# A change to a kernel

A Trainium2 kernel in Tile. Each change is traced through the code before it is run; then its result is given, and at the end why.

## The inputs

From the reference program:

~~~python
D_MODEL = 1024
BATCH = 1
SEQ = 1024
DEPTH = 1
HEAD_DIM = 64
ATTN_HEADS = 8
RWKV_HEADS = 8
ATTN_WIDTH = ATTN_HEADS * HEAD_DIM
RWKV_WIDTH = RWKV_HEADS * HEAD_DIM
MIX_WIDTH = ATTN_WIDTH + RWKV_WIDTH
DECAY_LORA = 64
ICLR_LORA = 64
GATE_LORA = 128
RWKV_COLS = 3 * RWKV_WIDTH + DECAY_LORA + ICLR_LORA + GATE_LORA
IN_COLS = 3 * ATTN_WIDTH + RWKV_COLS
DILATED_PATTERNS = ((128, 1), (512, 4), (2048, 16))
ATTN_BLOCK = 128
D_FF = -(-8 * D_MODEL // (3 * 256)) * 256
NORM_EPS = 1e-6
LNX_EPS = 64e-5
kernel_name = 'hymba_dilated_attn_rwkv7_swiglu'
_first_inputs = setup_inputs
_narrow_inputs = setup_inputs
~~~

The reference program's inputs, by name, type and shape:

~~~text
x: float32 [1, 1024, 1024]
norm1_g: float32 [1, 1024]
w_in: float32 [1, 1024, 3328]
q_norm_g: float32 [1, 64]
k_norm_g: float32 [1, 64]
attn_out_g: float32 [1, 512]
rwkv_mu: float32 [1, 1792]
w0: float32 [1, 512]
w2: float32 [1, 64, 512]
a0: float32 [1, 512]
a2: float32 [1, 64, 512]
g2: float32 [1, 128, 512]
k_k: float32 [1, 512]
k_a: float32 [1, 512]
r_k: float32 [1, 8, 64]
lnx_g: float32 [1, 512]
lnx_b: float32 [1, 512]
w_out: float32 [1, 1024, 1024]
norm2_g: float32 [1, 1024]
w_gate: float32 [1, 1024, 2816]
w_up: float32 [1, 1024, 2816]
w_down: float32 [1, 2816, 1024]
~~~

## The kernel

This version passes the check below. Parts that the changes do not touch are left out, as marked.

~~~python
import math
from contextlib import ExitStack
import concourse.bass as bass
import concourse.tile as tile
from concourse import mybir
from concourse._compat import with_exitstack
F32 = mybir.dt.float32
F32R = mybir.dt.float32r
AF = mybir.ActivationFunctionType
ALU = mybir.AluOpType
AX = mybir.AxisListType
PSUM = bass.MemoryType.PSUM
DRAM = bass.MemoryType.DRAM
S = 1024
D = 1024
KT = 8
DFF = 2816
NFF = DFF // 128
HB = 512
LC = 64
NC8 = HB // LC
GS = 2
NW = 5
NLAST = 3
KAPPA = -0.5 * math.exp(-0.5)
V_MU, V_W0, V_A0, V_KK, V_KA, V_RK, V_QG, V_KG, NV = 0, 14, 18, 22, 26, 30, 34, 35, 36
C_ID, C_MASK, C_IND, C_SCAN, C_UINIT, NCST = 0, 128, 256, 258, 770, 1026
NFIX = C_MASK
LAG = {"PE": 200, "ACT": 145, "DVE": 140, "POOL": 65, "SP": 900}
OWN = {"PE": 0, "ACT": 100, "DVE": 130, "POOL": 95, "SP": 900}
def bc(ap, shape):
    return ap.broadcast_to(shape)
class Op:
    def __init__(self, eng, name, fn, a, k):
        self.eng, self.name, self.fn, self.a, self.k = eng, name, fn, a, k
class Lane:
    def __init__(self, kind, eng):
        self.kind, self.eng = kind, eng
    def __getattr__(self, name):
        fn = getattr(self.eng, name)
        return lambda *a, **k: Op(self.kind, name, fn, a, k)
class Wait:
    def __init__(self, *marks):
        self.marks = marks
class Mark:
    def __init__(self, mark):
        self.mark = mark
class Get:
    def __init__(self, kind="bank", n=None):
        self.kind, self.n = kind, n
class Free:
    def __init__(self, tag, kind="bank"):
        self.tag, self.kind = tag, kind
class Stream:
    def __init__(self, gen, rank):
        self.gen, self.rank, self.head, self.t, self.done, self.gift = gen, rank, None, 0.0, False, None
class Flow:
    def __init__(self):
        self.now, self.clk, self.marks, self.streams = 0.0, {}, {}, []
        self.slots, self.keys, self.count, self.shared = {}, {}, {}, set()
        self.free = {}
    def tile(self, pool, shape, dtype, name, tag=None, bufs=1):
        tag = tag or name
        t = pool.tile(shape, dtype, name=name, tag=tag, bufs=bufs)
        n = self.count.get((id(pool), tag), 0)
        self.count[id(pool), tag] = n + 1
        self.keys[t.tensor.name] = id(pool), tag, n % bufs
        return t
    def add(self, rank, gen):
        s = Stream(gen, rank)
        s.t = self.now
        self.streams.append(s)
        self.streams.sort(key=lambda s: s.rank)
        return s
    def scan(self, op):
        def size(ap):
            n = 1
            for d in ap.shape[1:]:
                n *= d
            return n
        args = [("out" if i == 0 else "in", v) for i, v in enumerate(op.a)] + list(op.k.items())
        aps = [(k, v) for k, v in args if hasattr(v, "tensor")]
        op.wr = [self.keys[v.tensor.name] for k, v in aps if k in ("out", "accum_out") and v.tensor.name in self.keys]
        op.rd = [self.keys[v.tensor.name] for k, v in aps if k not in ("out", "accum_out") and v.tensor.name in self.keys]
        op.wr += [k for k in op.rd if k[0] in self.shared]
        n = max(size(v) for k, v in aps)
        ptr = sum(hasattr(op.k.get(k), "tensor") for k in ("scale", "bias", "scalar", "scalar1"))
        if op.eng == "PE":
            if op.name == "transpose":
                op.cost = 110
            else:
                n, m, k = size(op.k["out"]), size(op.k["lhsT"]), op.k["lhsT"].shape[0]
                passes = 1 if op.k["lhsT"].dtype != F32 else 2 if max(m, k) <= 64 else 4
                op.cost = 0.4167 * max(n, m) * passes + 3
        elif op.eng == "SP":
            op.bytes = 4 * max(size(v) * v.shape[0] for k, v in aps)
        elif op.eng == "POOL":
            op.cost = (280 if op.k.get("op") == ALU.pow else 100) + 93 * ptr + n * (168 if op.k.get("op") == ALU.pow else
                                            {"tensor_tensor": 2.15, "tensor_copy": 3.4}.get(op.name, 1.1))
        elif op.eng == "ACT":
            op.cost = 95 + 0.83 * n + 93 * ptr + 91 * ("accum_out" in op.k)
        else:
            op.cost = 65 + 1.04 * n + 64 * ptr
    def advance(self, s):
        while s.head is None and not s.done:
            gift, s.gift = s.gift, None
            try:
                s.head = s.gen.send(gift)
            except StopIteration:
                s.done = True
            if isinstance(s.head, Mark):
                self.marks[s.head.mark] = s.t
                s.head = None
            elif isinstance(s.head, Free):
                self.free[s.head.kind][s.head.tag] = s.t
                s.head = None
            elif isinstance(s.head, Op):
                self.scan(s.head)
    def ready(self, s):
        op = s.head
        if isinstance(op, Wait):
            if any(m not in self.marks for m in op.marks):
                return None
            return max(self.marks[m] for m in op.marks)
        if isinstance(op, Get):
            t, n = sorted(self.free[op.kind].values()), op.n or 1
            return t[n - 1] if len(t) >= n else None
        r = self.clk.get(op.eng, 0.0)
        if op.eng == "SP":
            r = max(r, self.clk.get("queues", 0.0) - 3000)
        for keys, which in ((op.rd, 0), (op.wr, 0), (op.wr, 1)):
            for k in keys:
                if k in self.slots:
                    for e, t in self.slots[k][which].items():
                        if e != op.eng or (e == "SP" and (keys is op.rd or which)):
                            r = max(r, t + LAG[e] + (60 if op.eng == "PE" else 0))
                        elif keys is op.rd and which == 0:
                            r = max(r, t + OWN[e])
        return r
    def issue(self, s, r):
        op = s.head
        s.head = None
        if isinstance(op, Wait):
            return
        if isinstance(op, Get):
            free = self.free[op.kind]
            s.gift = sorted(free, key=free.get)[:op.n or 1]
            for tag in s.gift:
                del free[tag]
            if op.n is None:
                s.gift = s.gift[0]
            return
        start = max(r, self.now)
        if op.eng == "SP":
            self.clk["SP"] = start + 475
            end = max(start + 1125, self.clk.get("queues", 0.0)) + op.bytes / 360
            self.clk["queues"] = end
        else:
            self.clk[op.eng] = end = start + op.cost
        for keys, which in ((op.rd, 1), (op.wr, 0)):
            for k in keys:
                self.slots.setdefault(k, ({}, {}))[which][op.eng] = end
        s.t = end + (LAG["SP"] if op.eng == "SP" else 0)
        self.emit(op)
    def emit(self, op):
        op.fn(*op.a, **op.k)
    def run(self, until):
        while True:
            best = None
            for s in self.streams:
                self.advance(s)
            for s in self.streams:
                if s.done:
                    continue
                r = self.ready(s)
                if r is None:
                    continue
                if best is None or r < best[0]:
                    best = r, s
                    if r <= self.now:
                        break
            self.streams = [s for s in self.streams if not s.done]
            if all(s.done for s in until):
                return
            assert best, [(s.gen.__name__, s.head.marks) for s in self.streams if isinstance(s.head, Wait)]
            self.now = max(self.now, best[0])
            self.issue(best[1], best[0])
@with_exitstack
def hymba_kernel(ctx: ExitStack, tc: tile.TileContext, x, w_in, w2a2, g2, w_out, w_gate, w_up,
                 w_down, vecs, norm1_g, norm2_g, attn_out_g, lnx_g, lnx_b, cst, tab, out):
    nc = tc.nc
    ctx.enter_context(tc.manual_schedule())
    flow = Flow()
    ACT, DVE, POOL = Lane("ACT", nc.scalar), Lane("DVE", nc.vector), Lane("POOL", nc.gpsimd)
    PE, SP = Lane("PE", nc.tensor), Lane("SP", nc.sync)
    T = flow.tile
    const = ctx.enter_context(tc.tile_pool(name="const", bufs=1))
    psum = ctx.enter_context(tc.tile_pool(name="psum", bufs=1, space=PSUM))
    dram = ctx.enter_context(tc.tile_pool(name="dram", bufs=1, space=DRAM))
    flow.shared.add(id(psum))
    flow.free["bank"] = {f"bank{i}": 0.0 for i in range(4)}
    def bank(tag):
        return T(psum, [128, 512], F32, tag, bufs=2 if tag == "chain" else 1)
    cs = const.tile([128, NFIX], F32, name="cs")
    vc = const.tile([128, NV], F32, name="vc")
    ident = cs[:, C_ID:C_ID + 128]
    idb = const.tile([64, 64], mybir.dt.bfloat16, name="idb")
    nhalf = const.tile([128, 16], F32, name="nhalf")
    omm = const.tile([128, 14], F32, name="omm")
    w0h = const.tile([128, 8], F32, name="w0h")
    kah = const.tile([128, 8], F32, name="kah")
    indr = const.tile([128, 8], F32, name="indr")
    def col(i):
        return vc[:, i:i + 1]
    qk_d = [[dram.tile([512, S], F32, name=f"{n}{p}_d") for p in "hl"] for n in "qk"]
    rkv_d = dram.tile([1536, S], F32, name="rkv_d")
    v_d = dram.tile([S, 512], F32, name="v_d")
    mix_d = dram.tile([S, 512], F32, name="mix_d")
    def pow_rsqrt(o, i):
        return POOL.tensor_tensor(out=o, in0=i, in1=nhalf[:, 0:o.shape[1]], op=ALU.pow)
    def split(src, hi, lo, eng=DVE):
        yield ACT.activation(hi, src, AF.Copy)
        yield eng.tensor_tensor(out=lo, in0=src, in1=hi.bitcast(F32), op=ALU.subtract)
    def passes(hi_a, lo_a, hi_b, lo_b):
        return ((hi_a, hi_b), (hi_a, lo_b), (lo_a, hi_b))
    def transposes(ps, src, n=4):
        for j in range(n):
            yield PE.transpose(out=ps[:, j * 128:(j + 1) * 128], in_=src[:, j * 128:(j + 1) * 128], identity=ident)
    def transpose_split(src, hi, lo):
        for g in range(2):
            tag = yield Get()
            ps = bank(tag)
            yield from transposes(ps, src[:, 512 * g:512 * g + 512])
            n = 4 // len(hi[g])
            for j, (h, l) in enumerate(zip(hi[g], lo[g])):
                yield from split(ps[:, 128 * n * j:128 * n * j + 128 * n].rearrange("p (k t) -> p k t", k=n), h, l)
            yield Free(tag)
    def mm3(out, a, b, asl, bsl, ks=range(KT)):
        n, last = 0, 3 * len(ks) - 1
        for x_, y_ in passes(*a, *b):
            for k in ks:
                yield PE.matmul(out=out, lhsT=x_[:, k, asl], rhs=y_[:, k, bsl], start=(n == 0), stop=(n == last))
                n += 1
    def norm_T(pool, xt, xn, gbc, hi, lo, e):
        ss = T(pool, [128, 1], F32, f"nss{e}")
        yield ACT.activation(xn, xt, AF.Square, accum_out=ss)
        rs = T(pool, [128, 1], F32, f"nrs{e}")
        yield POOL.tensor_scalar(out=ss, in0=ss, scalar1=1.0 / D, scalar2=1e-6, op0=ALU.mult, op1=ALU.add)
        yield pow_rsqrt(rs, ss)
        yield DVE.scalar_tensor_tensor(out=xn, in0=xt, scalar=rs[:, 0:1], in1=gbc, op0=ALU.mult, op1=ALU.mult)
        yield from transpose_split(xn, hi, lo)
    px = tc.tile_pool(name="px", bufs=1)
    PX = px.__enter__()
    p1 = tc.tile_pool(name="p1", bufs=1)
    P1 = p1.__enter__()
    def inputs(h, q, n):
        if h:
            return [T(P1, [128, 4, HB], F32R, f"xn1{q}{n}")]
        if q == 0:
            return [T(PX, [128, 4, HB], F32R, f"xn0{n}", tag="x0", bufs=2)]
        return [T(PX, [128, 2, HB], F32R, f"xn1{n}{j}", tag="x1", bufs=4) for j in range(2)]
    xin = [[[inputs(h, q, n) for n in "hl"] for q in range(2)] for h in range(2)]
    tc.swap_default_side()
    pr = tc.tile_pool(name="pr", bufs=1)
    PR = pr.__enter__()
    tc.swap_default_side()
    pw = tc.tile_pool(name="pw", bufs=1)
    PW = pw.__enter__()
    rc = PR.tile([128, NCST - NFIX], F32, name="rc")
    smask = rc[:, 0:128]
    ind = rc[:, C_IND - NFIX:C_IND - NFIX + 2]
    w2a2s = PR.tile([128, 512], F32, name="w2a2s")
    g2s = PR.tile([128, 512], F32, name="g2s")
    wa = [T(PR, [128, HB], F32, f"wa{h}") for h in range(2)]
    gl = [T(PR, [128, HB], F32, f"gl{h}") for h in range(2)]
    Ssets = [[T(PR, [128, 128], F32, f"S{i}{p}") for p in range(2)] for i in range(2)]
    xts = {}
    def intake():
        gbc = T(PR, [128, D], F32, "gbc", tag="N")
        xts["g"] = gbc
        for i in range(8):
            tag, bufs = ([("M", 3)] * 3 + [("VS", 2)] * 2 + [("ra", 3)] * 3)[i]
            xts[i] = T(PR, [128, D], F32, "xt", tag=tag, bufs=bufs)
        for i in range(8):
            yield SP.dma_start(xts[i], x[i * 128:(i + 1) * 128, :])
            if i == 0:
                yield SP.dma_start(cs, cst[:, 0:NFIX])
                yield SP.dma_start(gbc, bc(norm1_g, [128, D]))
            yield Mark(("xin", i))
        yield SP.dma_start(vc, vecs)
        yield Mark("vecs")
        yield SP.dma_start(rc, cst[:, NFIX:NCST])
        yield SP.dma_start(w2a2s, w2a2)
        yield SP.dma_start(g2s, g2)
        yield Mark("constants")
    def prepare():
        yield POOL.memset(nhalf, -0.5)
        yield Wait("vecs")
        yield DVE.tensor_scalar(out=omm, in0=vc[:, V_MU:V_MU + 14], scalar1=-1.0, scalar2=1.0, op0=ALU.mult, op1=ALU.add)
        yield DVE.tensor_scalar(out=w0h, in0=vc[:, V_W0:V_W0 + 8], scalar1=0.5, scalar2=None, op0=ALU.mult)
        yield DVE.tensor_scalar(out=kah[:, 0:4], in0=vc[:, V_KA:V_KA + 4], scalar1=0.5, scalar2=None, op0=ALU.mult)
        yield DVE.tensor_scalar(out=kah[:, 4:8], in0=vc[:, V_KA:V_KA + 4], scalar1=-0.5, scalar2=1.0, op0=ALU.mult, op1=ALU.add)
        yield DVE.tensor_copy(idb, cs[0:64, C_ID:C_ID + 64])
        for p in Ssets:
            for s in p:
                yield POOL.memset(s, 0.0)
        yield Wait("constants")
        for b in range(4):
            yield DVE.tensor_scalar(out=indr[:, 2 * b:2 * b + 2], in0=ind, scalar1=col(V_RK + b), scalar2=None, op0=ALU.mult)
        yield Mark("prepared")
    def norms(e):
        for i in range(e, 8, 2):
            h, o = i // 4, 128 * (i % 4)
            xn = T(PR, [128, D], F32, "xn", tag=("kb", "kbT")[e], bufs=1 + e)
            yield Wait(("xin", i))
            yield from norm_T(PR, xts[i], xn, xts["g"], *[[[t[:, :, o:o + 128] for t in xin[h][q][n]] for q in range(2)] for n in range(2)], e)
            yield Mark(("x", i))
    w_in_v = w_in.rearrange("(k p) c -> p k c", p=128)
    blocks = ["wa", "gl"]
    for b in range(4):
        blocks += [("rkv", 4 + b), ("rkv", b), ("rkv", 8 + b)]
    for g in range(4):
        blocks += [("qk", 0, g), ("qk", 1, g), ("v", g)]
    def column(blk):
        if blk == "wa":
            return 1536 + 12 * 128
        if blk == "gl":
            return 1536 + 13 * 128
        if blk[0] == "rkv":
            return 1536 + blk[1] * 128
        if blk[0] == "qk":
            return 512 * blk[1] + 128 * blk[2]
        return 1024 + 128 * blk[1]
    weights, products = {}, {}
    turns = [(u, (0, 1)) for u in range(len(blocks) - NLAST)] + [(u, (h,)) for h in range(2) for u in range(len(blocks) - NLAST, len(blocks))]
    def load_in():
        for n, (u, hs) in enumerate(turns):
            c0 = column(blocks[u])
            for q in range(2):
                raw = T(PW, [128, 4, 128], F32, "inraw", bufs=2)
                yield SP.dma_start(raw, w_in_v[:, 4 * q:4 * q + 4, c0:c0 + 128])
                if 2 * n + q >= 3:
                    yield Wait(("inused", 2 * n + q - 3))
                hi = T(PW, [128, 4, 128], F32R, "inhi", bufs=3)
                lo = T(PW, [128, 4, 128], F32R, "inlo", bufs=3)
                yield from split(raw, hi, lo, POOL)
                weights["in", n, q] = hi, lo
                yield Mark(("inw", n, q))
    def load_weights(pool, srcs, name, rbufs=1, sbufs=2, eng=DVE):
        for u, src in enumerate(srcs):
            raw = T(pool, [128, KT, 128], F32, name + "raw", bufs=rbufs)
            yield SP.dma_start(raw, src)
            if u >= sbufs:
                yield Wait((name, u - sbufs, 1))
            hi = T(pool, [128, KT, 128], F32R, name + "hi", bufs=sbufs)
            lo = T(pool, [128, KT, 128], F32R, name + "lo", bufs=sbufs)
            yield from split(raw, hi, lo, eng)
            weights[name, u] = hi, lo
            yield Mark((name + "w", u))
    def inproj():
        users, m = {}, 0
        for n, (u, hs) in enumerate(turns):
            for q in range(2):
                yield Wait(("inw", n, q))
                for h in hs:
                    if q == 0:
                        mm = m % 2
                        yield Wait(*([("taken",) + users[mm]] if mm in users else []), *([("x", i) for i in range(4 * h, 4 * h + 4)] if u == 0 else []))
                        products[u, h] = bank(f"mm{mm}")
                        users[mm] = u, h
                        m += 1
                    i = 0
                    for a, b in passes(*weights["in", n, q], *xin[h][q]):
                        for k in range(4):
                            yield PE.matmul(out=products[u, h], lhsT=a[:, k, :], rhs=b[k * len(b) // 4][:, k % (4 // len(b)), :], start=(q == 0 and i == 0), stop=(q == 1 and i == 11))
                            i += 1
                    if q:
                        yield Mark(("in", u, h))
                yield Mark(("inused", 2 * n + q))
    lasts = {}
    def feed(h):
        for u, blk in enumerate(blocks):
            yield Wait(("in", u, h))
            ps = products[u, h]
            yield Wait("prepared", "constants")
            if blk in ("wa", "gl") or blk[0] == "rkv":
                c = 12 if blk == "wa" else 13 if blk == "gl" else blk[1]
                t = {"wa": wa, "gl": gl}[blk][h] if blk in ("wa", "gl") else T(PW, [128, HB], F32, f"stage{h}", bufs=2)
                yield ACT.activation(t, ps, AF.Copy, scale=omm[:, c:c + 1])
                yield DVE.scalar_tensor_tensor(out=t[:, 1:], in0=ps[:, 0:HB - 1], scalar=col(V_MU + c), in1=t[:, 1:],
                                               op0=ALU.mult, op1=ALU.add)
                if h == 0:
                    lasts[c] = T(PW, [128, 1], F32, "last", bufs=2)
                    yield DVE.tensor_scalar(out=lasts[c], in0=ps[:, HB - 1:HB], scalar1=col(V_MU + c), scalar2=None, op0=ALU.mult)
                    yield Mark(("last", c))
                yield Mark(("taken", u, h))
                if h == 1:
                    yield Wait(("last", c))
                    yield DVE.tensor_tensor(out=t[:, 0:1], in0=t[:, 0:1], in1=lasts[c], op=ALU.add)
                if blk == "wa":
                    yield ACT.activation(t[0:64, :], t[0:64, :], AF.Tanh)
                    yield Mark(("wa", h))
                elif blk == "gl":
                    yield ACT.activation(t, t, AF.Tanh, scale=0.5)
                    yield POOL.tensor_scalar(out=t, in0=t, scalar1=0.5, scalar2=0.5, op0=ALU.mult, op1=ALU.add)
                    yield Mark(("gl", h))
                else:
                    yield SP.dma_start(rkv_d[c * 128:(c + 1) * 128, h * HB:(h + 1) * HB], t)
                    yield Mark(("rkv", c, h))
            elif blk[0] == "qk":
                _, which, g = blk
                hs = slice(h * HB, (h + 1) * HB)
                sq = T(PW, [128, HB], F32, f"sqf{h}", tag=f"tmpf{h}")
                yield ACT.activation(sq, ps, AF.Square)
                qs = T(PW, [128, HB], F32, f"qs{h}", tag=f"stage{h}", bufs=2)
                yield ACT.activation(qs, ps, AF.Copy, scale=col((V_QG, V_KG)[which]))
                yield Mark(("taken", u, h))
                sm = T(PR, [128, 8], F32, f"smf{h}")
                yield from square_sums(sm, sq)
                yield DVE.tensor_scalar(out=sm, in0=sm, scalar1=1.0 / 64, scalar2=1e-6, op0=ALU.mult, op1=ALU.add)
                rs = T(PR, [128, 8], F32, f"rsf{h}")
                yield pow_rsqrt(rs, sm)
                if which == 0:
                    yield POOL.tensor_scalar(out=rs, in0=rs, scalar1=0.125, scalar2=None, op0=ALU.mult)
                ex = T(PW, [128, 8, 64], F32, f"exf{h}", tag=f"tmpf{h}")
                yield from head_spread(rs, ex)
                tag = yield Get()
                rb = bank(tag)
                yield from transposes(rb, ex.rearrange("p a b -> p (a b)"))
                yield DVE.tensor_tensor(out=qs, in0=qs, in1=rb, op=ALU.mult)
                yield Free(tag)
                qh = T(PW, [128, HB], F32R, f"qh{h}", tag=f"tmpf{h}")
                yield ACT.activation(qh, qs, AF.Copy)
                yield POOL.tensor_tensor(out=qs.bitcast(F32R), in0=qs, in1=qh.bitcast(F32), op=ALU.subtract)
                yield SP.dma_start(qk_d[which][0][128 * g:128 * g + 128, hs], qh.bitcast(F32))
                yield SP.dma_start(qk_d[which][1][128 * g:128 * g + 128, hs], qs)
                yield Mark(("qk", which, g, h))
            else:
                g = blk[1]
                vf = T(PW, [128, HB], F32, f"vf{h}", tag=f"stage{h}", bufs=2)
                yield ACT.activation(vf, ps, AF.Copy)
                yield Mark(("taken", u, h))
                tag = yield Get()
                pt = bank(tag)
                yield from transposes(pt, vf)
                vo = T(PW, [128, 4, 128], F32, f"vo{h}", tag=f"stage{h}", bufs=2)
                yield ACT.activation(vo, pt.rearrange("p (j d) -> p j d", j=4), AF.Copy)
                yield Free(tag)
                yield SP.dma_start(v_d[h * HB:(h + 1) * HB, 128 * g:128 * g + 128].rearrange("(j p) c -> p j c", p=128), vo)
                yield Mark(("v", g, h))
    def head_sums(ps, sq, ind=ind):
        for j in range(4):
            yield PE.matmul(out=ps[:, 2 * j:2 * j + 2], lhsT=sq[:, j * 128:(j + 1) * 128], rhs=ind, start=True, stop=True)
    def square_sums(sm, sq):
        tag = yield Get()
        ps = bank(tag)
        yield from transposes(ps, sq)
        yield DVE.tensor_reduce(out=sm, in_=ps.rearrange("p (a d) -> p a d", d=64), axis=AX.X, op=ALU.add)
        yield Free(tag)
    def head_spread(rs, ex):
        yield ACT.activation(ex, bc(rs.rearrange("p (a b) -> p a b", b=1), [128, 8, 64]), AF.Copy)
    uinit = rc[:, C_UINIT - NFIX:C_UINIT - NFIX + 256].rearrange("p (i t) -> p i t", i=8)
    units = {}
    ulist = [(0, 0), (1, 0), (0, 1), (2, 0), (1, 1), (3, 0), (2, 1), (3, 1)]
    def rt(name, shape, bufs=1, tag=None):
        return T(PR, shape, F32, name, tag=tag, bufs=bufs)
    def decays():
        for n in range(8):
            b, hf = ulist[n]
            if n == 0:
                yield Wait(("x", 7), ("x", 6), "prepared", "constants")
            else:
                yield Wait(("kb", n - 1))
            cu = rt("cu", [128, HB])
            ta = rt("ta", [128, HB])
            yield Wait(("wa", hf))
            tag = yield Get()
            zw = bank(tag)
            yield PE.matmul(out=zw, lhsT=w2a2s[0:64, b * 128:(b + 1) * 128], rhs=wa[hf][0:64, :], start=True, stop=True)
            yield ACT.activation(cu, zw, AF.Tanh, scale=0.5, bias=w0h[:, b:b + 1])
            yield POOL.tensor_scalar(out=cu, in0=cu, scalar1=KAPPA, scalar2=KAPPA, op0=ALU.mult, op1=ALU.add)
            za = bank(tag)
            yield PE.matmul(out=za, lhsT=w2a2s[64:128, b * 128:(b + 1) * 128], rhs=wa[hf][64:128, :], start=True, stop=True)
            yield ACT.activation(ta, za, AF.Tanh, scale=0.5, bias=w0h[:, 4 + b:5 + b])
            yield Free(tag)
            units[n] = u = {"ta": ta}
            yield Mark(("ta", n))
            sc = rc[:, C_SCAN - NFIX:C_SCAN - NFIX + HB]
            ccv = cu.rearrange("p (c l) -> p c l", c=NC8)
            yield DVE.tensor_tensor_scan(out=cu, data0=sc, data1=cu, initial=0.0, op0=ALU.mult, op1=ALU.add)
            u["E"] = E = rt("E", [128, NC8, LC + 1])
            yield ACT.activation(E[:, :, 1:LC + 1], ccv, AF.Exp)
            yield POOL.memset(E[:, :, 0:1], 1.0)
            u["Ei"] = Ei = rt("Ei", [128, HB])
            yield ACT.activation(Ei, cu, AF.Exp, scale=-1.0)
            yield Mark(("E", n))
    def keys():
        for n in range(8):
            b, hf = ulist[n]
            if n:
                yield Wait(("kb", n - 1), ("bonus", n - 1))
            else:
                yield Wait(("x", 7), ("x", 6), "prepared", "constants")
            rx, kx = [rt(nm, [128, HB]) for nm in ("rx", "kx")]
            for i, t in ((1, kx), (0, rx)):
                yield Wait(("rkv", 4 * i + b, hf))
                yield SP.dma_start(t, rkv_d[(4 * i + b) * 128:(4 * i + b + 1) * 128, hf * HB:(hf + 1) * HB])
            sq = rt("sq", [128, HB], tag="tmpprep")
            yield ACT.activation(sq, kx, AF.Square, scale=col(V_KK + b))
            sm = rt("sm", [128, 8])
            yield from square_sums(sm, sq)
            yield DVE.tensor_scalar(out=sm, in0=sm, scalar1=1e-24, scalar2=None, op0=ALU.max)
            rs = rt("rs", [128, 8])
            yield pow_rsqrt(rs, sm)
            yield Wait(("ta", n))
            u = units[n]
            ta = u["ta"]
            m = rt("m", [128, HB], tag="tmpprep")
            yield POOL.tensor_scalar(out=m, in0=ta, scalar1=kah[:, b:b + 1], scalar2=kah[:, 4 + b:5 + b], op0=ALU.mult, op1=ALU.add)
            k2 = rt("k2", [128, HB])
            yield DVE.tensor_tensor(out=k2, in0=kx, in1=m, op=ALU.mult)
            ex = rt("ex", [128, 8, 64], tag="tmpprep")
            yield from head_spread(rs, ex)
            tag = yield Get()
            rb = bank(tag)
            yield from transposes(rb, ex.rearrange("p a b -> p (a b)"))
            kkn = rt("kkn", [128, HB])
            yield DVE.scalar_tensor_tensor(out=kkn, in0=kx, scalar=col(V_KK + b), in1=rb, op0=ALU.mult, op1=ALU.mult)
            yield Free(tag)
            u.update(rx=rx, k2=k2, kkn=kkn)
            yield Mark(("keys", n))
    def scoring():
        for n in range(8):
            b, hf = ulist[n]
            yield Wait(("E", n), ("keys", n))
            u = units[n]
            E, Ei, rx, k2, kkn, ta = (u[k] for k in ("E", "Ei", "rx", "k2", "kkn", "ta"))
            Eiv = Ei.rearrange("p (c l) -> p c l", c=NC8)
            kknv = kkn.rearrange("p (c l) -> p c l", c=NC8)
            if n >= 3:
                yield Wait(("chain", n - 3))
            if n:
                yield Wait(("kbT", n - 1))
            ec = rt("ec", [128, NC8], bufs=3)
            ra = rt("ra", [128, NC8, 128], bufs=3)
            kb = rt("kb", [128, NC8, 128])
            yield DVE.tensor_tensor(out=ra[:, :, LC:], in0=kknv, in1=E[:, :, 0:LC], op=ALU.mult)
            yield DVE.scalar_tensor_tensor(out=kkn, in0=ta, scalar=1.0, in1=kkn, op0=ALU.add, op1=ALU.mult)
            yield DVE.tensor_tensor(out=ra[:, :, 0:LC], in0=rx.rearrange("p (c l) -> p c l", c=NC8), in1=E[:, :, 1:], op=ALU.mult)
            yield POOL.tensor_copy(ec, E[:, :, LC:LC + 1].rearrange("p c a -> p (c a)"))
            yield DVE.scalar_tensor_tensor(out=kb[:, :, LC:], in0=kknv, scalar=-0.5, in1=Eiv, op0=ALU.mult, op1=ALU.mult)
            yield DVE.tensor_tensor(out=kb[:, :, 0:LC], in0=k2.rearrange("p (c l) -> p c l", c=NC8), in1=Eiv, op=ALU.mult)
            u.update(ra=ra, ec=ec, kb=kb)
            yield Mark(("kb", n))
            yield POOL.tensor_tensor(out=k2, in0=rx, in1=k2, op=ALU.mult)
            u["M"] = M = rt("M", [128, 2, NC8, 128], bufs=3)
            mk = bc(smask.rearrange("p (a t) -> p a t", a=1), [128, 4, 128])
            for g in range(2):
                for e in range(2):
                    tag = yield Get()
                    ps = bank(tag)
                    for i in range(4):
                        c = 4 * g + i
                        yield PE.matmul(out=ps[:, i * 128:(i + 1) * 128], lhsT=kb[64 * e:64 * e + 64, c, :],
                                        rhs=ra[64 * e:64 * e + 64, c, :], start=True, stop=True)
                    Me = M[:, e, 4 * g:4 * g + 4, :]
                    psv = ps.rearrange("p (i t) -> p i t", i=4)
                    if e:
                        yield ACT.activation(Me, psv, AF.Copy)
                        yield Free(tag)
                        yield POOL.tensor_tensor(out=Me, in0=Me, in1=mk, op=ALU.mult)
                    else:
                        yield DVE.tensor_tensor(out=Me, in0=psv, in1=mk, op=ALU.mult)
                        yield Free(tag)
            yield Mark(("M", n))
            if n >= 4:
                yield Wait(("post", n - 4))
            tag = yield Get()
            bs = bank(tag)
            yield from head_sums(bs, k2, indr[:, 2 * b:2 * b + 2])
            yield Mark(("bonus", n))
            u["bon"] = bon = rt("bon", [128, 8], bufs=4)
            yield DVE.tensor_copy(bon, bs[:, 0:8])
            yield Free(tag)
            yield Mark(("bon", n))
    def sides():
        for n in range(8):
            b, hf = ulist[n]
            if n >= 2:
                yield Wait(("post", n - 2))
            yield Wait(("rkv", 8 + b, hf), ("E", n))
            vx = rt("vx", [128, HB], tag="gt")
            yield SP.dma_start(vx, rkv_d[(8 + b) * 128:(9 + b) * 128, hf * HB:(hf + 1) * HB])
# ... lines 594 to 601 left out
            VS = rt("VS", [128, 4, 2, 128], bufs=2)
# ... lines 603 to 622 left out
    def invert():
        for n in range(8):
# ... lines 625 to 634 left out
            N = Nf[:, 0:1024].rearrange("p (s t) -> p s t", s=32)
            yield POOL.memset(Nf[:, 0:1024:33], 1.0)
            U = rt("U", [128, 8, 32], bufs=2)
# ... lines 638 to 645 left out
    def merge():
        for n in range(8):
            yield Wait(("U", n))
            U, M = units[n]["U"], units[n]["M"]
# ... lines 650 to 670 left out
    def chain():
        for n in range(8):
# ... lines 673 to 680 left out
            def vside(c):
                vs = VS[:, c // 2, c % 2, :]
                X = bank("chain")
                yield PE.matmul(out=X[0:64, 510:512], lhsT=idb, rhs=idb[:, 0:2], start=True, stop=False, skip_group_check=True)
                for e in range(2):
                    yield PE.matmul(out=X[64:128, 64 * e:64 * e + 64], lhsT=M[0:64, e, c, 64:128], rhs=vs[0:64, 64 * e:64 * e + 64],
                                    start=(e == 0), stop=False, skip_group_check=True)
                return X, vs
            nxt = yield from vside(0)
            for c in range(NC8):
# ... lines 691 to 697 left out
                R = rt("R", [128, 128], bufs=2)
# ... lines 699 to 708 left out
                if gc < 15:
                    for e in range(2):
                        o = slice(64 * e, 64 * e + 64)
                        if gc > 0:
                            yield DVE.scalar_tensor_tensor(out=Sn[o, o], in0=X[o, 256 + 64 * e:320 + 64 * e], scalar=ec[o, c:c + 1],
                                                           in1=Sp[o, o], op0=ALU.mult, op1=ALU.add)
                        else:
                            yield DVE.tensor_scalar(out=Sn[o, o], in0=X[o, 256 + 64 * e:320 + 64 * e], scalar1=ec[o, c:c + 1],
                                                    scalar2=None, op0=ALU.mult)
# ... lines 718 to 724 left out
    def post():
        def b8(t):
            return bc(t.rearrange("p (a b) -> p a b", b=1), [128, 8, 64])
        for n in range(8):
            b, hf = ulist[n]
            yield Wait(("sides", n), ("bon", n))
            u = units[n]
            yield Wait(("gl", hf), *([("vt", n + 1)] if n < 7 else []))
            u["gt"] = gt = rt("gt", [128, 4, 128], bufs=1)
            tag = yield Get()
# ... lines 735 to 771 left out
    def attn_load():
        for n, (hf, h) in enumerate(visits):
# ... lines 774 to 777 left out
            L = HB * (hf + 1)
            if n == 0:
                yield Wait(("in", len(blocks) - 1, 0))
            kk = T(PX, [128, 2 * S], F32R, "kk", tag="x0", bufs=2)
            Q2 = T(PX, [128, HB], F32R, "q2", tag="x1", bufs=4)
            bias = T(PX, [128, S], F32, "bias", tag="x1", bufs=4)
            KH, KL = kk[:, 0:S], kk[:, S:2 * S]
# ... lines 785 to 816 left out
    pacc = ctx.enter_context(tc.tile_pool(name="pacc", bufs=1, reuse_waits="tile"))
    po_ = tc.tile_pool(name="po", bufs=1, reuse_waits="tile")
    PO = po_.__enter__()
    tc.swap_default_side()
    pa = tc.tile_pool(name="pa", bufs=1, reuse_waits="tile")
    PA = pa.__enter__()
# ... lines 823 to 828 left out
        tiles = range(4 * hf, 4 * hf + 4)
        order += [(h, i) for h in range(6) for i in tiles] + [(h, i) for i in tiles for h in (6, 7)]
    def attend(w):
        while order:
# ... lines 833 to 838 left out
            L = 128 * (i + 1)
            parts = [(n0, min(L, n0 + 512)) for n0 in range(0, L, 512)]
            sb = sbs[w].pop() if sbs[w] else T(PA, [128, S], F32, f"sb{w}")
            mx = T(PA, [128, 2], F32, f"mx{w}")
            work = []
# ... lines 844 to 849 left out
            for q, (n0, n1, tag, ps) in enumerate(work):
                yield DVE.tensor_tensor_reduce(out=sb[:, n0:n1], in0=ps[:, 0:n1 - n0], in1=bias[:, S - L + n0:S - L + n1],
                                               op0=ALU.add, op1=ALU.max, scale=1.0, scalar=-3e38, accum_out=mx[:, q:q + 1])
                yield Free(tag)
            if L > 512:
                yield DVE.tensor_scalar(out=mx[:, 0:1], in0=mx[:, 0:1], scalar1=mx[:, 1:2], scalar2=-1.0, op0=ALU.max, op1=ALU.mult)
            else:
                yield DVE.tensor_scalar(out=mx[:, 0:1], in0=mx[:, 0:1], scalar1=-1.0, scalar2=None, op0=ALU.mult)
            yield ACT.activation(sb[:, 0:L], sb[:, 0:L], AF.Exp, bias=mx[:, 0:1], accum_out=den[:, i, e:e + 1])
# ... lines 859 to 874 left out
    def finish():
# ... lines 876 to 878 left out
        for g, i0, i1 in parts:
# ... lines 880 to 890 left out
            yield pow_rsqrt(ro, sf)
            eng = POOL if g < 3 else DVE
            yield eng.tensor_tensor(out=Of, in0=Of, in1=bc(ro.rearrange("p (a b) -> p a b", b=1), [128, 2 * ni, 64]), op=ALU.mult)
            yield eng.tensor_tensor(out=Oc, in0=Oc, in1=bc(agb[:, 128 * g:128 * g + 128].rearrange("p (a t) -> p a t", a=1), [128, ni, 128]), op=ALU.mult)
# ... lines 895 to 906 left out
    def load_wo():
        for n, k in enumerate((4, 5, 6, 7, 0, 1, 2, 3)):
            if n == 4:
                yield Wait(("mixed", 0, 3))
            wo[k] = [T(PA if n < 4 else PO, [128, D], F32R, f"wo{l}{k}") for l in "hl"]
            for h in range(2):
                hs = slice(h * HB, (h + 1) * HB)
                raw = T(PO, [128, HB], F32, "woraw", bufs=2)
                yield SP.dma_start(raw, w_out[k * 128:(k + 1) * 128, hs])
                yield from split(raw, wo[k][0][:, hs], wo[k][1][:, hs])
            yield Mark(("wo", k))
    def residual():
        for i in range(8):
            yield Wait(("mixed", 0, i), ("wo", 7))
            yield SP.dma_start(acc[i], x[i * 128:(i + 1) * 128, :])
            yield Mark(("residual", i))
        yield SP.dma_start(g2bc, bc(norm2_g, [128, D]))
        yield Mark("g2")
    def mix_load():
        for i in range(8):
            yield Wait(*rounds[0][1][i], *([("mixed", 0, i - 2)] if i >= 2 else []))
            mixes[i] = T(PA, [128, 512], F32, f"mixr{i}")
            yield SP.dma_start(mixes[i], mix_d[i * 128:(i + 1) * 128, :])
            yield Mark(("mix", 0, i))
    def mix_T():
        for n, (r, i) in enumerate(steps):
            nk = len(rounds[r][0])
            if n >= 2:
                yield Wait(("outp",) + steps[n - 2])
            yield Wait(*([("mix", 0, i)] if r == 0 else rounds[1][1][i]))
            mh = T(PO, [128, 4, 128], F32R, "mh", bufs=2)
            ml = T(PO, [128, 4, 128], F32R, "ml", bufs=2)
            tag = yield Get()
            ps = bank(tag)
            if r == 0:
                yield from transposes(ps, mixes[i], nk)
            else:
                for g in range(nk):
                    yield PE.transpose(out=ps[:, 128 * g:128 * g + 128], in_=pairs[g][0][:, i].rearrange("p e d -> p (e d)"), identity=ident)
# ... lines 946 to 949 left out
    def outproj():
        for n, (r, i) in enumerate(steps):
# ... lines 952 to 954 left out
            for hf in range(2):
# ... lines 956 to 960 left out
                for a, w in ((mh, 0), (mh, 1), (ml, 0)):
                    for j, k in enumerate(ks):
                        yield PE.matmul(out=ps, lhsT=a[:, j, :], rhs=wo[k][w][:, hs], start=(m == 0), stop=(m == 3 * len(ks) - 1))
                        m += 1
                yield Mark(("osum", r, i, hf))
            yield Mark(("outp", r, i))
    def add_up():
        for r, i in steps:
            yield Wait(("residual", i))
            for hf in range(2):
                hs = slice(hf * HB, (hf + 1) * HB)
                yield Wait(("osum", r, i, hf))
                yield DVE.tensor_tensor(out=acc[i][:, hs], in0=sums[r, i, hf], in1=acc[i][:, hs], op=ALU.add)
                yield Mark(("added", r, i, hf))
    def norms2(e, ne, half, pool):
        for i in range(4 * half + e, 4 * half + 4, ne):
            o = 128 * (i % 4)
            yield Wait("g2", ("added", 1, i, 0), ("added", 1, i, 1))
            xn = T(pool, [128, D], F32, f"nxn{e}")
            yield from norm_T(pool, acc[i], xn, g2bc, *[[[t[half][:, 4 * q:4 * q + 4, o:o + 128]] for q in range(2)] for t in (xnh, xnl)], e)
            yield Mark(("x2", i))
    def first_round():
        yield Wait(("outp", 0, 7))
# ... lines 984 to 989 left out
    pf = ctx.enter_context(tc.tile_pool(name="pf", bufs=1, reuse_waits="tile"))
# ... lines 991 to 1000 left out
    PG = ctx.enter_context(tc.tile_pool(name="pg", bufs=1, reuse_waits="tile"))
# ... lines 1002 to 1004 left out
    def ffproj():
        for u in range(2 * NFF):
            yield Wait(("ffw", u))
            for h in range(2):
                yield Wait(*([("fftaken", u - 1, h)] if u else [("x2", i) for i in range(4 * h, 4 * h + 4)]))
                tag = yield Get()
                ps = bank(tag)
                yield from mm3(ps, weights["ff", u], (xnh[h], xnl[h]), slice(0, 128), slice(0, HB))
                products["ff", u, h] = ps, tag
                yield Mark(("ff", u, h))
# ... lines 1015 to 1035 left out
    def load_down():
        for f in range(NFF):
            raw = T(PG, [128, D], F32, "wdraw")
            yield SP.dma_start(raw, w_down[f * 128:(f + 1) * 128, :])
            if f >= 2 * GS - 1:
                yield Wait(("down", (f - 2 * GS + 1) // GS))
            dh = T(PG, [128, D], F32R, "dh", bufs=2 * GS - 1)
            dl = T(PG, [128, D], F32R, "dl", bufs=2 * GS - 1)
            yield from split(raw, dh, dl)
            downs[f] = dh, dl
            yield Mark(("d", f))
# ... lines 1047 to 1068 left out
    def accumulate():
        m = 0
        for g in range(NFF // GS):
            for i in range(8):
                for hf in range(2):
                    cs_ = slice(hf * HB, (hf + 1) * HB)
                    yield Wait(("dsum", m))
                    yield DVE.tensor_tensor(out=acc[i][:, cs_], in0=products["down", m], in1=acc[i][:, cs_], op=ALU.add)
                    yield Mark(("added", m))
                    m += 1
                if g == NFF // GS - 1:
                    yield SP.dma_start(out[i * 128:(i + 1) * 128, :], acc[i])
    flow.run([flow.add(21, load_down()), flow.add(22, hidden()),
              flow.add(23, accumulate()), flow.add(24, down()), flow.add(25, ffproj())])
_INS = ["x", "w_in", "w2a2", "g2", "w_out", "w_gate", "w_up", "w_down", "vecs", "norm1_g", "norm2_g",
# ... lines 1084 to 1100 left out
def _layout(inputs):
# ... lines 1102 to 1107 left out
    cols += [np.tile(a[n].reshape(64), 2)[:, None] for n in ("q_norm_g", "k_norm_g")]
# ... lines 1109 to 1113 left out
def kernel(**inputs):
    import concourse.bacc as _bacc
    from concourse.bass_utils import run_bass_kernel_spmd as _run
    w = _layout(inputs)
    nc = _bacc.Bacc("TRN2", target_bir_lowering=False, num_devices=1)
    arrays = {f"in_{n}_dram": w[n] for n in _INS}
    args = [nc.dram_tensor(f"in_{n}_dram", w[n].shape, mybir.dt.from_np(w[n].dtype), kind="ExternalInput").ap() for n in _INS]
    args.append(nc.dram_tensor("out_0_dram", (S, D), F32, kind="ExternalOutput").ap())
    with tile.TileContext(nc) as tc:
        hymba_kernel(tc, *args)
    r = _run(nc, [arrays], core_ids=[0])
    return r.results[0]["out_0_dram"].reshape(1, S, D)
~~~

## The check

Each version is built for the chip and then run in the instruction-level simulator with its race detector on. The run must end, and the outputs must be finite and agree with the reference within bounds. A version can fail by a data race, a semaphore race, a deadlock, NaN or inf, wrong values, a read of memory that it has not written, or a refusal by the build. The simulator fills memory that was never written with NaN and refuses most reads of bytes that still belong to an earlier tile. Tile gives a tile its slot at its first write; tiles of one tag take their slots in the order in which the code first writes them, while other ready work may be reordered; a deadlock over slots is found when the kernel is built.

## Change 1, to the kernel above

~~~diff
--- before.py
+++ after.py
@@ -21,6 +21,7 @@
 NC8 = HB // LC
 GS = 2
 NW = 5
+NFIRST = 3
 NLAST = 3
 KAPPA = -0.5 * math.exp(-0.5)
 V_MU, V_W0, V_A0, V_KK, V_KA, V_RK, V_QG, V_KG, NV = 0, 14, 18, 22, 26, 30, 34, 35, 36
@@ -332,7 +333,8 @@
             return 512 * blk[1] + 128 * blk[2]
         return 1024 + 128 * blk[1]
     weights, products = {}, {}
-    turns = [(u, (0, 1)) for u in range(len(blocks) - NLAST)] + [(u, (h,)) for h in range(2) for u in range(len(blocks) - NLAST, len(blocks))]
+    turns = [(u, (h,)) for h in range(2) for u in range(NFIRST)] + [(u, (0, 1)) for u in range(NFIRST, len(blocks) - NLAST)]
+    turns += [(u, (h,)) for h in range(2) for u in range(len(blocks) - NLAST, len(blocks))]
     def load_in():
         for n, (u, hs) in enumerate(turns):
             c0 = column(blocks[u])
@@ -365,7 +367,7 @@
                 for h in hs:
                     if q == 0:
                         mm = m % 2
-                        yield Wait(*([("taken",) + users[mm]] if mm in users else []), *([("x", i) for i in range(4 * h, 4 * h + 4)] if u == 0 else []))
+                        yield Wait(*([("taken",) + users[mm]] if mm in users else []), *([("x", i) for i in range(4 * h, 4 * h + 4)] if u < max(1, NFIRST) else []))
                         products[u, h] = bank(f"mm{mm}")
                         users[mm] = u, h
                         m += 1
~~~

### Trace

1. Hunks in order.
   - Hunk 1 adds the integer `NFIRST = 3`.
   - Hunk 2 rebuilds `turns`: blocks 0..2 run once for h=0 and then once for h=1, the middle blocks keep `(0, 1)`, and the last three stay split. It touches the turn index n used by `("inw", n, q)`, `("inused", ...)`, `inraw`/`inhi`/`inlo`, and the order of banks `mm0`/`mm1`. It also alters the order in which `feed(0)` and `feed(1)` are released.
   - Hunk 3 applies the `("x", i)` wait to u < 3.

2. Turn counts. `blocks` has 2 + 12 + 12 = 26 entries. Before there were 23 + 6 = 29 turns; now there are 6 + 20 + 6 = 32. Both `load_in` and `inproj` enumerate the same list. Does the weight ring still match? `weights["in", n, q]` is keyed by n, and tile 2n+q waits `("inused", 2 * n + q - 3)` with `bufs=3`. Trip n=0 has no wait until index 3 (n=1, q=1), which waits for index 0. Index 63 waits for index 60. Every index is marked after its matmuls, so the weight side holds, and reloading w_in columns is only a DRAM read.

3. Product banks. The order is (0,0) mm0, (1,0) mm1, (2,0) mm0, (0,1) mm1, (1,1) mm0, (2,1) mm1, (3,0) mm0, (3,1) mm1. (2,0) waits `taken` (0,0), (0,1) waits `taken` (1,0), (1,1) waits `taken` (2,0), and (3,0) waits `taken` (1,1). Each `start=True` therefore follows the issue of both feed reads of that bank, and Tile tracks the bank dependency. Could a half's accumulation be split by another group in its bank? In a turn with two halves the two groups sit in different banks, so no `first_mm` clears a partner's bits.

4. Activations. (0,1) reads `xin[1]`, written by `norms` for x 4..7. It waits for those marks because u=0, and (1,1) and (2,1) wait for the same marks. The h=0 turns wait for x 0..3. All reads have writers ahead of them.

5. Carry column between halves. `feed(0)` does `lasts[c] = T(PW, [128, 1], F32, "last", bufs=2)` and writes it with a DVE `tensor_scalar`. `feed(1)` reads it with `yield DVE.tensor_tensor(out=t[:, 0:1], in0=t[:, 0:1], in1=lasts[c], op=ALU.add)`. Two slots exist. How many `last` tiles does feed(0) write before feed(1) reads one?

   Old order: (0,0), (0,1), (1,0), (1,1), (2,0). (1,1) needs `taken` (0,1), which is marked directly before the read of lasts[12]. Feed(0)'s third write needs `in` (2,0), a whole product later. Two slots were enough.

6. New order, by hand. Feed(0) u=0 writes lasts[12] into slot 0, and u=1 writes lasts[13] into slot 1. `in` (2,0) depends only on `taken` (0,0) and weights, so u=2 writes lasts[4], the third tile of the tag, which needs slot 0. The reader of slot 0 is feed(1) at u=0, behind `yield Wait(("in", u, h))`, that is `in` (0,1). That product starts after (2,0) on PE and takes 24 matmuls of 512 columns, about 216 ns each by the scheduler's own cost line, so about 5 µs. Feed(0) needs one ACT copy and two DVE ops after `in` (2,0), roughly 2 µs in the cost model. "prepared" has already been met, because `taken` (0,0) came before (2,0).

   Norm work on DVE hardly competes, since (0,1) also waits for x 4..7. The emitted DVE order is thus: write lasts[4], later read lasts[12].

7. Does something close this? No `Wait` in feed(0) names the reader of `last`; `("last", c)` points the other way, from writer to reader. `ctx.enter_context(tc.manual_schedule())` keeps the emitted order. `Flow.keys` maps lasts[12] and lasts[4] to one slot, but `ready` there only estimates times and tracks already issued accesses, so it does not hold the write back.

   Tile must give lasts[4] the slot at its first write, yet lasts[12] is released only after its read, which stands later in the same DVE stream. The write waits for a release that needs an instruction behind it. This is a cycle on slots, and the build looks for such cycles.

8. Remaining tags. `stage0` and `stage1` are per half, and `wa`/`gl` are per-half tiles. With u=3 onward the pairs alternate again. The last three blocks are ("qk",0,3), ("qk",1,3) and ("v",3), which carry no `last` tile, so splitting them by half is harmless where splitting 0..2 is not. `attn_load` still waits `("in", len(blocks) - 1, 0)`, and the h=0 reads of `xin[0]` all precede that mark. The omitted parts of `attn_load` and `sides` do not decide this.

9. Weighing. One fault was found: three `last` tiles are live in two slots, with the third writer ahead of the first reader on DVE. Nothing runs before it, since it arises while the kernel is built. A slot cycle is a deadlock. The forecast is a deadlock over the tag `last`.

Verdict before the run: it deadlocks (chance of passing: 5 in 100).

### Result

The version deadlocked.

~~~text
DeadlockException: Deadlock detected!
Tile last_490 (needed by I-495, InstTensorScalarPtr from kernel.py::167) is waiting for a slot of tag 'last' (without tag= or offset=, a tile's tag is its name) of pool 'pw' (bufs=2); all of that tag's slots are held by last_391, last_432.
Tile mm0_519 (needed by I-520, InstMatmult from kernel.py::167) is waiting for a slot of tag 'mm0' (without tag= or offset=, a tile's tag is its name) of pool 'psum' (bufs=1); all of that tag's slots are held by mm0_419.
Tile inraw_580 (needed by I-581, InstDMACopy from kernel.py::167) is waiting for a slot of tag 'inraw' (without tag= or offset=, a tile's tag is its name) of pool 'pw' (bufs=2); all of that tag's slots are held by inraw_531, inraw_555.
If the tiles on a line above must be live at the same time, raise bufs= for their tag or give some of them another tag.
  line 1124, in kernel: with tile.TileContext(nc) as tc:
~~~

## Trying a fix

Steps 5 to 7 found this fault: last_490 is the third `last` tile, and last_391 and last_432 hold both slots of that tag in `pw`. The waits of mm0_519 and inraw_580 follow from it. A repair must supply one slot for each of the `NFIRST` blocks.

~~~diff
--- before.py
+++ after.py
@@ -393,5 +393,5 @@
                                                op0=ALU.mult, op1=ALU.add)
                 if h == 0:
-                    lasts[c] = T(PW, [128, 1], F32, "last", bufs=2)
+                    lasts[c] = T(PW, [128, 1], F32, "last", bufs=max(2, NFIRST))
                     yield DVE.tensor_scalar(out=lasts[c], in0=ps[:, HB - 1:HB], scalar1=col(V_MU + c), scalar2=None, op0=ALU.mult)
                     yield Mark(("last", c))
~~~

Three slots hold the three carries. The fourth write follows `in` (3,0), whose bank waits for `taken` (1,1); by then `feed(1)` has emitted its read of the first carry. Later turns alternate again, so each reused slot already has its reader ahead. The extra [128, 1] tile adds little to `pw`, though the space total rests partly on left-out lines. A slot fault further on, hidden by this one, is the remaining risk. Chance of passing: 88 in 100.

The patched version passed the check.

The run confirms that three slots remove the deadlock and that `pw` fits; the patched version was not run on a chip. The patch cures the fault for the check and keeps the new `turns`. One phrase is too strong: "A repair must supply one slot for each". With two slots, a wait in `feed(0)` for a new mark set after the first carry's read would do by the code; that version was not run.

## Why change 1 failed

The deciding rule, from the message, is that tiles of one tag that must be live together need as many `bufs`, or other tags. Before the change the paired turns kept within two: (1,1) waits for `taken` (0,1) on `mm1` and stands before (2,0), so `feed(1)` reached its first carry read before `feed(0)` wrote a third.

On a chip. The build stops while the instructions are being ordered, so no program exists and nothing reaches a chip.

The trace in hindsight. The forecast was right, and by the real cause; steps 6 and 7 decided it. Two details are inexact, and neither changes a conclusion. Step 3 speaks of "both feed reads" of a bank, but for the blocks that carry a `last` tile `feed(0)` reads it three times, the third being the write of `lasts[c]`, all before `taken`. Step 6 says that `in` (2,0) depends only on `taken` (0,0) and weights, but the third hunk also makes it wait for x 0..3, which (0,0) had already waited for.

The bank order in step 3 gives `mm0` to (0,0), (2,0) and (1,1), which fits the message's line on `mm0_519`.

The order of the write before the read in step 6 rested on the scheduler's cost estimate, and the failing run settles it. The patched version passed with the new turn order unchanged, so no second fault stood behind this one in the check.

To carry over. When a loop order is split so that one consumer stream starts several turns after its producer, count how many handoff tiles are written before the first is read, and compare that with the tag's `bufs`. Check too that the releasing read does not stand behind the blocked write, in one engine's stream or through a chain of waits.
